# A change to a kernel

A Trainium2 kernel in raw Bass. Each change is traced through the code before it is run; then its result is given, and at the end why.

## The inputs

From the reference program:

~~~python
D_MODEL = 1024
BATCH = 1
SEQ = 1024
DEPTH = 1
MEM_LEN = 256
ROPE_THETA = 10000.0
MAX_POS_OFFSET = 1024
RET_HEADS = 4
RET_DK = 64
RET_DV = 64
RET_CHUNK = 128
RET_W = RET_HEADS * RET_DV
SGU_GROUPS = 4
SGU_DIM = 64
SGU_CHUNK = 128
SGU_W = SGU_GROUPS * SGU_DIM
MLA_HEADS = 8
MLA_Q_RANK = 256
MLA_KV_RANK = 128
MLA_NOPE = 64
MLA_ROPE = 32
MLA_V = 64
MLA_W = MLA_HEADS * MLA_V
ATTN_BLOCK = 128
D_MIX = RET_W + SGU_W + MLA_W
IN_COLS = 4 * RET_W + 2 * SGU_W + MLA_Q_RANK + MLA_KV_RANK + MLA_ROPE
XA_HEADS = 4
XA_DIM = 128
XA_W = XA_HEADS * XA_DIM
N_EXPERTS = 16
N_GROUPS = 4
EXPERTS_PER_GROUP = N_EXPERTS // N_GROUPS
TOP_K = 2
D_EXPERT = 256
DEEPNORM_ALPHA = (2 * DEPTH) ** 0.25
DEEPNORM_BETA = (8 * DEPTH) ** -0.25
LN_EPS = 1e-5
kernel_name = 'hybrid_retention_sgu_mla_moe'
~~~

The reference program's inputs, by name, type and shape:

~~~text
x: float32 [1, 1024, 1024]
mem: float32 [1, 256, 1024]
positions: int32 [1, 1024]
w_in: float32 [1, 1024, 1952]
w_out: float32 [1, 1024, 1024]
sgu_ln_g: float32 [1, 256]
sgu_ln_b: float32 [1, 256]
sgu_w: float32 [1, 4, 128, 128]
sgu_b: float32 [1, 4, 128]
mla_q_norm_g: float32 [1, 256]
mla_w_uq: float32 [1, 256, 768]
mla_kv_norm_g: float32 [1, 128]
mla_w_ukv: float32 [1, 128, 1024]
xa_wq: float32 [1, 1024, 512]
xa_wk: float32 [1, 1024, 512]
xa_wv: float32 [1, 1024, 512]
xa_wo: float32 [1, 512, 1024]
ln_mix_g: float32 [1, 1024]
ln_mix_b: float32 [1, 1024]
ln_xa_g: float32 [1, 1024]
ln_xa_b: float32 [1, 1024]
ln_moe_g: float32 [1, 1024]
ln_moe_b: float32 [1, 1024]
router_w: float32 [1024, 16]
router_bias: float32 [16]
expert_w_gate: float32 [1, 16, 1024, 256]
expert_w_up: float32 [1, 16, 1024, 256]
expert_w_down: float32 [1, 16, 256, 1024]
~~~

## The kernel

This version passes the check below. Parts that the changes do not touch are left out, as marked.

~~~python
import math
import concourse.bass as bass
import numpy as np
from concourse import mybir
f32 = mybir.dt.float32
f32r = mybir.dt.float32r
i32 = mybir.dt.int32
bf16 = mybir.dt.bfloat16
ACT = mybir.ActivationFunctionType
ALU = mybir.AluOpType
AX = mybir.AxisListType
P = 128
S, D = 1024, 1024
NT = S // P
KD = D // P
MEM = 256
# ... lines 17 to 20 left out
MH, NOPE, ROPE, MV = 8, 64, 32, 64
MQ = NOPE + ROPE
QR, KVR = 256, 128
MW = MH * MV
XH, XD = 4, 128
# ... lines 26 to 38 left out
CH_QK, CH_VG, CH_UV, CH_LAT = range(4)
# ... lines 40 to 42 left out
C_ID, C_MASK, C_DEC, C_QDEC, C_INNER, C_ST, C_FREQ, C_TRI = 0, 128, 256, 768, 1024, 1280, 1282, 1346
# ... lines 44 to 47 left out
def constants():
# ... lines 49 to 53 left out
    for h in range(RH):
# ... lines 55 to 58 left out
        rows = slice(RD * (h % 2), RD * (h % 2) + RD)
# ... lines 60 to 69 left out
    def at(name, kib, shape, dt=f32):
        return nc.alloc_sbuf_tensor_at(name, shape, dt, offset=SBUF_BASE + int(kib * 1024))
    return at
def over(ap, shape):
    return ap.broadcast_to(shape)
def project(nc, k):
    at, A = k.at, k.dram
# ... lines 77 to 101 left out
    EARLY, LATE = slice(0, HALF), slice(HALF, S)
# ... lines 103 to 119 left out
    with nc.psum_tensor("unit_ps", [P, 4, 512], f32) as ps, \
            nc.Block() as block:
        units = [(c, t) for c in (CH_QK, CH_LAT, CH_UV, CH_VG) for t in range(NT)]
        order = [CH_QK, CH_LAT, CH_UV, CH_VG]
        BANKS = 4
        def slice_free(eng, c, s):
            if c and s < KD - 1:
                eng.wait_ge(w_slice_used, (c - 1) * (KD - 1) + s + 1)
            elif c:
                eng.wait_ge(unit_summed, c * NT)
        def next_slices(u, split_w):
# ... lines 131 to 134 left out
            elif c and u % NT == 0:
                split_w(c, KD - 1)
        @block.sync
        def _(sp):
            for c in range(4):
# ... lines 140 to 155 left out
                if c == 0:
                    sp.dma_start(gsg[:], over(A["sgu_ln_g"], [P, SW])).then_inc(norm_loaded, 16)
                    sp.dma_start(bsg[:], over(A["sgu_ln_b"], [P, SW])).then_inc(norm_loaded, 16)
# ... lines 159 to 167 left out
        def _(act):
# ... lines 169 to 190 left out
            for u, (c, t) in enumerate(units):
# ... lines 192 to 194 left out
                if c == CH_VG:
# ... lines 196 to 198 left out
                    act.activation(xraw[:, t % 2, 0:RW], ps[:, b, RW:2 * RW], ACT.Tanh, scale=0.5).then_inc(act_part, 1)
                elif c == CH_UV:
                    act.activation(k.su[:, t, :], ps[:, b, 0:SW], ACT.Copy).then_inc(act_part, 1)
                elif c == CH_LAT:
# ... lines 203 to 208 left out
        def _(pe):
            def part(u, s):
                c, t = units[u]
# ... lines 212 to 223 left out
                elif t == NT - 1:
# ... lines 225 to 229 left out
            for u in range(BANKS, len(units)):
# ... lines 231 to 234 left out
        def _(dve):
# ... lines 236 to 246 left out
            def reduce_angles(s):
# ... lines 248 to 251 left out
                if s == 2:
# ... lines 253 to 255 left out
                    link(dve.tensor_tensor(ang[:], over(posf[:, :, None], [P, NT, NF]), over(freq, [P, NT, NF]), ALU.mult))
                elif s == 3:
                    link(dve.tensor_scalar(turns[:], ang[:], 1.0 / (2 * math.pi), magic, ALU.mult, ALU.add))
                    link(dve.tensor_scalar(turns[:], turns[:], magic, None, ALU.subtract))
                elif s in (4, 5):
                    for part in ((p1, p2) if s == 4 else (p3,)):
                        link(dve.scalar_tensor_tensor(ang[:], turns[:], -part, ang[:], ALU.mult, ALU.add))
                elif s == 6:
# ... lines 264 to 267 left out
            def prepare_weights():
# ... lines 269 to 273 left out
                dve.tensor_tensor(k.wsg[:], k.wsg[:], over(k.cst[:, None, C_TRI:C_TRI + P], [P, SG, P]), ALU.mult)\
# ... lines 275 to 291 left out
            for u, (c, t) in enumerate(units):
# ... lines 293 to 302 left out
                if c == CH_QK:
                    x = ps[:, b, :].rearrange("p (g f) -> p g f", f=32)
                    cb, sb_ = over(k.cos[:, t:t + 1, 0:32], [P, 16, 32]), over(k.sin[:, t:t + 1, 0:32], [P, 16, 32])
# ... lines 306 to 312 left out
                elif c == CH_LAT:
# ... lines 314 to 323 left out
                elif c == CH_UV:
# ... lines 325 to 357 left out
def prepare(nc, k):
    at, A, cst = k.at, k.dram, k.cst
# ... lines 360 to 370 left out
    qtok = at("q_tok", 89, [P, 2, MH, MQ])
    ta = at("mla_rope_a", 95, [P, MH, ROPE])
    tb = at("mla_rope_b", 96, [P, MH, ROPE])
    kd = at("ret_kd", 97, [P, 2, RH, RD])
    on = at("ret_on", 99, [P, RH, RD])
    ident = cst[:, C_ID:C_ID + P]
# ... lines 377 to 404 left out
    with nc.psum_tensor("banks2", [P, 8, 512], f32) as ps, \
# ... lines 406 to 415 left out
        def _(pe):
            def latents_T(t):
                if t:
                    pe.wait_ge(kr_copied, t)
                pe.transpose(ps[:, 0, 0:P], k.cq[:, t, 0:P], ident)
                pe.transpose(ps[:, 0, P:2 * P], k.cq[:, t, P:2 * P], ident)
                pe.transpose(ps[:, 0, 2 * P:3 * P], k.ckv[:, t, :], ident)
                pe.transpose(ps[0:ROPE, 0, 3 * P:4 * P], k.kr[:, t, :], ident).then_inc(lat_t, 1)
            def ret_T(t):
                if t:
                    pe.wait_ge(qk_copied, t)
                for j in range(4):
                    last = pe.transpose(ps[:, 1, j * P:(j + 1) * P], k.qk[:, t, j * P:(j + 1) * P], ident)
# ... lines 429 to 431 left out
            for t in range(NT):
# ... lines 433 to 439 left out
                pe.matmul(ps[:, 2, :], lat[:, b, QR:QR + KVR], wukv[:, MW:2 * MW], start=True, stop=True).then_inc(v_sum, 1)
# ... lines 441 to 444 left out
                for h in (0, 2, 1, 3):
                    r = slice(RD * (h % 2), RD * (h % 2) + RD)
# ... lines 447 to 484 left out
                for h in range(MH):
                    last = pe.transpose(ps[0:MQ, 3 + h // 4, (h % 4) * P:(h % 4 + 1) * P], qtok[:, b, h, :], ident)
                last.then_inc(q_t, 1)
        @block.scalar
        def _(act):
# ... lines 490 to 497 left out
            for t in range(NT):
                tok = slice(t * P, (t + 1) * P)
# ... lines 500 to 508 left out
                for j in range(2):
                    act.activation(k.kT[0:NOPE, j:MH:2, tok],
# ... lines 511 to 513 left out
                for j in range(2 if t + 1 < NT else 1):
                    act.activation(k.qT[0:MQ, t, 4 * j:4 * j + 4, :],
                                   ps[0:MQ, 3 + j, :].rearrange("p (h t) -> p h t", t=P), ACT.Copy, scale=MLA_SCALE)\
                       .then_inc(qT_copied, 1)
        @block.vector
        def _(dve):
# ... lines 520 to 525 left out
            for t in range(NT):
                b = t % 2
                tok = slice(t * P, (t + 1) * P)
                dve.wait_ge(lat_copied, t + 1)
                dve.tensor_copy(k.kT[NOPE:MQ, :, tok], over(ps[0:ROPE, 0:1, 3 * P:4 * P], [ROPE, MH, P]))\
# ... lines 531 to 543 left out
                for j in range(2):
                    cb, sb_ = (over(z[:, t:t + 1, 32:64], [P, 4, ROPE]) for z in (k.cos, k.sin))
# ... lines 546 to 559 left out
                for g in range(SG):
                    dve.scalar_tensor_tensor(k.mixA[:, t, RW + g * SD:RW + (g + 1) * SD], ps[:, 7, RW + g * SD:RW + (g + 1) * SD],
                                             sgb[:, g:g + 1], k.su[:, t, g * SD:(g + 1) * SD], ALU.add, ALU.mult)
                if t + 1 < NT:
                    dve.wait_ge(kv_sum, t + 1)
                    for h in range(RH):
                        r = slice(RD * (h % 2), RD * (h % 2) + RD)
# ... lines 567 to 576 left out
                    link(dve.scalar_tensor_tensor(k.mixA[:, t, 0:RW], on[:].rearrange("p h d -> p (h d)"), 0.5, k.sg[:, t, :],
# ... lines 578 to 582 left out
        @block.gpsimd
        def _(pool):
            chain = [0]
            def link(ins):
                chain[0] += 1
                ins.then_inc(pool_chain, 1)
                pool.wait_ge(pool_chain, chain[0])
            link(pool.memset(half4[:], -0.5))
            for t in range(NT):
                if t >= 2:
                    pool.wait_ge(kv_sum, t - 1)
                if t + 1 < NT:
                    pool.tensor_tensor(kd[:, t % 2].rearrange("p h d -> p (h d)"), k.qk[:, t, RW:2 * RW],
                                       cst[:, C_INNER:C_INNER + RW], ALU.mult).then_inc(kd_made, 1)
                pool.wait_ge(var_ready, t + 1)
                link(pool.tensor_scalar(ve4[:, :, None], mv4[:, :, 1:2], EPS, None, ALU.add))
# ... lines 599 to 605 stand in the diff
    wraw = k.w_out_raw
    whi = at("wo_hi", 105, [P, KD, D], f32r)
    wlo = at("wo_lo", 137, [P, KD, D], f32r)
    g = at("ln1_g", 30, [P, D])
    b = at("ln1_b", 34, [P, D])
    st = at("ln1_st", 201.625, [P, 2, 6])
    mv = at("ln1_mv", 201.6875, [P, 2, 2])
    rs = at("ln1_rs", 201.75, [P, 2])
    half = at("ln1_half", 201.875, [P, 1])
    ident = cst[:, C_ID:C_ID + P]
    x1 = k.x1
    tmp = at("ln1_tmp", 202, [P, D])
    memT = k.memT
# ... lines 619 to 625 stand in the diff
    x_late_loaded = k.sem("x_late_loaded")
    scored, pv_done, (probs_copied, probs_all), o_taken, gated = (done[n] for n in ("scored", "values", "probs_copied", "taken", "gated"))
    tps = sps
    acc = others
    k.mix_last = acc[NT % 2][:].rearrange("p j c -> p (j c)"), g, b, summed, taken
    class Mix:
        @staticmethod
        def sync(sp):
            def tokens(t, there):
                sp.dma_start(x1[:, t, 0:D], A["x"][t * P:(t + 1) * P, :]).then_inc(there, 16)
            sp.wait_ge(*scored)
            sp.dma_start(g[:], over(A["ln_mix_g"], [P, D])).then_inc(loaded, 16)
            sp.dma_start(b[:], over(A["ln_mix_b"], [P, D])).then_inc(loaded, 16)
            sp.wait_ge(*pv_done)
            for t in (0, 1, 2, 5):
                tokens(t, loaded)
            sp.wait_ge(keys_sum, XH - KEYS_EARLY)
            for t in (3, 4, 6, 7):
                tokens(t, x_late_loaded)
            for s in range(KD):
                sp.dma_start(k.wv[:, s, :], A["xa_wv"][s * P:(s + 1) * P, :]).then_inc(k.wv_loaded, 16)
            sp.wait_ge(mix_t, NT)
            sp.dma_start(k.wq_raw[:], A["xa_wq"].rearrange("(s p) n -> p s n", p=P)).then_inc(k.wq_loaded, 16)
        @staticmethod
        def turn(pe, t):
            if t == 0:
                pe.wait_ge(gated, 1)
                pe.wait_ge(keys_taken, 1)
# ... lines 654 to 663 stand in the diff
            pe.wait_ge(k.mem_loaded, 16 * (1 + XH - KEYS_EARLY))
            for s in range(KD):
                last = pe.matmul(sps[:, 0, 0, 0:MEM], k.wk_late[0][:, s, :], k.memT[:, s, :], start=(s == 0), stop=(s == KD - 1))
            last.then_inc(keys_sum, 1)
        @staticmethod
        def tensor(pe):
            Mix.turn(pe, 1)
            for copied in probs_copied:
                pe.wait_ge(copied, probs_all)
            for s in range(KD):
                last = pe.matmul(acc[0][:, 0, 0:MEM], k.wk_late[1][:, s, :], k.memT[:, s, :], start=(s == 0), stop=(s == KD - 1))
            last.then_inc(keys_sum, 1)
            for t in range(NT):
                if 2 <= t + 1 < NT:
                    Mix.turn(pe, t + 1)
                if t == 1:
                    pe.wait_ge(keys_taken, XH - KEYS_EARLY)
                pe.wait_ge(m_lo, t + 1)
                if t == 0:
                    pe.wait_ge(o_taken, NT)
                if t >= 2:
                    pe.wait_ge(taken, t - 1)
                for s in range(KD):
                    if t == 0:
                        pe.wait_ge(w_lo, s + 1)
                    hi, lo = mhi[:, t % 2, s, :], mlo[:, t % 2, s, :]
                    for j in range(2):
                        o, c = acc[(t + 1) % 2][:, j, :], slice(512 * j, 512 * j + 512)
                        pe.matmul(o, hi, whi[:, s, c], start=(s == 0), stop=False)
                        pe.matmul(o, hi, wlo[:, s, c], start=False, stop=False)
                        last = pe.matmul(o, lo, whi[:, s, c], start=False, stop=(s == KD - 1))
                last.then_inc(summed, 1)
        @staticmethod
        def split_high(act, s):
            if s == 0:
                act.wait_ge(*scored)
                act.wait_ge(k.w_out_loaded, 16 * KD)
            act.activation(whi[:, s, :], wraw[:, s, :], ACT.Copy).then_inc(w_hi, 1)
# ... lines 702 to 708 stand in the diff
                    act.wait_ge(*pv_done)
                act.activation(mhi[:, t % 2].rearrange("p s c -> p (s c)"), tps[:, t % 2].rearrange("p j c -> p (j c)"), ACT.Copy)\
                   .then_inc(m_hi, 1)
                if t == 0:
                    for s in range(3, KD):
                        Mix.split_high(act, s)
        @staticmethod
        def key_out(dve, u):
            dve.wait_ge(keys_sum, u + 1)
            src = acc[0][:, 0, 0:MEM] if u else sps[:, 0, 0, 0:MEM]
            dve.tensor_copy(k.xkT[:, KEYS_EARLY + u, :], src).then_inc(keys_taken, 1)
        @staticmethod
# ... lines 721 to 726 stand in the diff
            dve.tensor_tensor(mlo[:, t % 2].rearrange("p s c -> p (s c)"), tps[:, t % 2].rearrange("p j c -> p (j c)"),
                              mhi[:, t % 2].rearrange("p s c -> p (s c)").bitcast(f32), ALU.subtract).then_inc(m_lo, 1)
        @staticmethod
        def vector(dve):
            chain = [0]
            def link(ins):
                chain[0] += 1
                ins.then_inc(dve_chain, 1)
                dve.wait_ge(dve_chain, chain[0])
            def norm(t):
                dve.wait_ge(rstd_ready, t + 1)
                link(dve.scalar_tensor_tensor(tmp[:], x1[:, t, 0:D], mv[:, t % 2, 0:1], g[:], ALU.subtract, ALU.mult))
                link(dve.scalar_tensor_tensor(x1[:, t, 0:D], tmp[:], rs[:, t % 2:t % 2 + 1], b[:], ALU.mult, ALU.add))
            for s in range(2, KD):
                Mix.split_low(dve, s)
                if s == 3:
# ... lines 743 to 748 stand in the diff
                dve.wait_ge(summed, t + 1)
                dve.scalar_tensor_tensor(x1[:, t, 0:D], x1[:, t, 0:D], ALPHA, acc[(t + 1) % 2][:].rearrange("p j c -> p (j c)"), ALU.mult, ALU.add)\
                   .then_inc(taken, 1)
                dve.wait_ge(taken, t + 1)
                for j in range(2):
                    last = dve.bn_stats(st[:, j, :], x1[:, t, 512 * j:512 * j + 512])
                link(last)
                dve.bn_aggr(mv[:, t % 2, :], st[:].rearrange("p j c -> p (j c)")).then_inc(var_ready, 1)
                if t:
                    norm(t - 1)
            norm(NT - 2)
        @staticmethod
        def gpsimd(pool):
            chain = [0]
            def link(ins):
# ... lines 764 to 771 stand in the diff
    return Mix
def attend(nc, k):
    at, A, cst = k.at, k.dram, k.cst
    prob = at("prob", 12, [P, 2, 2, 4 * P])
    probT = at("prob_T", 20, [P, 2, 2, 4 * P])
    nmx = at("neg_max", 28, [P, 2, 2])
    rsum = at("row_sum", 28.0625, [P, NT, MH])
    rinv = at("row_inv", 28.5, [P, NT, MH])
    zeros = at("zeros", 185, [P, ROW])
    k_hi = at("k_hi", 30, [P, MH, S], f32r)
    q_hi = at("q_hi", 189.25, [P, 2, MH, P], f32r)
    k_lo = at("k_lo", 105, [P, MH, S], f32r)
    q_lo = at("q_lo", 137, [P, NT, MH, P], f32r)
    SPLIT = 3
    ident = cst[:, C_ID:C_ID + P]
    units = [(i, h) for i in range(NT) for h in range(0, MH, 2 if i < 4 else 1)]
    older = len(k.used)
    scored = k.sem("scored")
    max_ready = k.sem("max_ready")
    exps = k.sem("exps")
    p_t = k.sem("p_t")
    pT_copied = k.sem("pT_copied")
    pT_copied_act = k.sem("pT_copied_act")
    pv_done = k.sem("pv_done")
    o_taken = k.sem("o_taken")
    dve_chain, zeroed = k.sem("chain3"), k.sem("zeroed")
    ret_normed, ret_gated = k.sem("ret_normed"), k.sem("ret_gated")
    keys_sum, keys_taken = k.sem("early_keys_sum"), k.sem("early_keys_taken")
    k_hi_made, q_hi_made, q_lo_made, k_lo_made, k_old_lo_made = (
        k.sem(n) for n in ("k_hi_made", "q_hi_made", "q_lo_made", "k_lo_made", "k_old_lo_made"))
    on, mv4, rs4, ret_ps = k.ret_last
    nc.clear_and_free_semaphores([s for s in k.used[:older] if s is not k.ret_rstd_ready and s is not k.early_loaded])
    with nc.psum_tensor("s_ps", [P, 2, 2, 512], f32) as sps, \
# ... lines 805 to 811 stand in the diff
            sp.wait_ge(zeroed, 1)
            for t in range(SLOTS // P):
                sp.dma_start(k.xs_dram[t * P:(t + 1) * P, :], zeros[:]).then_inc(k.rows_zeroed, 16)
                sp.dma_start(k.z_dram[t * P:(t + 1) * P, :], zeros[:, 0:D]).then_inc(k.rows_zeroed, 16)
            sp.wait_ge(keys_taken, KEYS_EARLY)
            sp.dma_start(k.memT[:], A["memT"].rearrange("(s p) n -> p s n", p=P)).then_inc(k.mem_loaded, 16)
            sp.wait_ge(k.rows_zeroed, 16 * 2 * (SLOTS // P))
            wk = A["xa_wk"].rearrange("(s p) n -> p s n", p=P)
            for h in range(KEYS_EARLY, XH):
                sp.dma_start(k.wk_late[h - KEYS_EARLY][:], wk[:, :, h * XD:(h + 1) * XD]).then_inc(k.mem_loaded, 16)
            for s in range(KD):
                sp.wait_ge(scored, units.index((s + 1, 0)) if s + 1 < NT else len(units))
                sp.dma_start(k.w_out_raw[:, s, :], A["w_out"][s * P:(s + 1) * P, :]).then_inc(k.w_out_loaded, 16)
            mix.sync(sp)
        def parts(u):
            i, h = units[u]
            return [(h, 0, i + 1), (h + 1, 0, i + 1)] if i < 4 else [(h, 0, 4), (h, 4, i + 1)]
        @block.tensor
        def _(pe):
            def scores(u):
                i = units[u][0]
# ... lines 833 to 836 left out
                if i == SPLIT:
                    pe.wait_ge(k_old_lo_made, units[u][1] // 2 + 1)
                if i >= SPLIT and units[u][1] == 0:
                    pe.wait_ge(q_lo_made, i - SPLIT + 1)
                    pe.wait_ge(k_lo_made, i - SPLIT + 1)
                for j, (h, a, z) in enumerate(parts(u)):
                    out, keys = sps[:, u % 2, j, 0:(z - a) * P], slice(a * P, z * P)
                    if i < SPLIT:
                        last = pe.matmul(out, k.qT[0:MQ, i, h, :], k.kT[0:MQ, h, keys], start=True, stop=True)
                    else:
                        pe.matmul(out, q_hi[0:MQ, i % 2, h, :], k_hi[0:MQ, h, keys], start=True, stop=False)
                        pe.matmul(out, q_hi[0:MQ, i % 2, h, :], k_lo[0:MQ, h, keys], start=False, stop=False)
                        last = pe.matmul(out, q_lo[0:MQ, i, h, :], k_hi[0:MQ, h, keys], start=False, stop=True)
                last.then_inc(scored, 1)
            def turn(u):
                pe.wait_ge(exps, 2 * (u + 1))
                for j, (h, a, z) in enumerate(parts(u)):
                    if u:
                        pe.wait_ge(pT_copied if j == 0 else pT_copied_act, u)
                    for m in range(z - a):
                        last = pe.transpose(tps[:, j, m * P:(m + 1) * P], prob[:, u % 2, j, m * P:(m + 1) * P], ident)
# ... lines 858 to 874 stand in the diff
                else:
                    pe.wait_ge(exps, 2 * h)
                for s in range(KD):
                    last = pe.matmul(sps[:, 1 - h, 0, 0:MEM], k.wk_early[h][:, s, :], k.mem_early[:, s, :], start=(s == 0), stop=(s == KD - 1))
                last.then_inc(keys_sum, 1)
            n = len(units)
            scores(0)
            early_keys(0)
            turn(0)
            scores(1)
            early_keys(1)
# ... lines 886 to 900 stand in the diff
            def keys_high(t):
                if t == 0:
                    act.wait_ge(ret_gated, 1)
                    act.wait_ge(keys_taken, KEYS_EARLY)
                tok = slice(t * P, (t + 1) * P)
                act.activation(k_hi[0:MQ, :, tok], k.kT[0:MQ, :, tok], ACT.Copy).then_inc(k_hi_made, 1)
            def queries_high(t):
                if t - 2 >= SPLIT:
                    act.wait_ge(scored, units.index((t - 1, 0)))
                act.activation(q_hi[0:MQ, t % 2], k.qT[0:MQ, t], ACT.Copy).then_inc(q_hi_made, 1)
            early = {3: 0, 4: 1, 5: 2, 7: SPLIT}
            for u in range(len(units) + 1):
                if u < len(units):
                    i, h = units[u]
                    act.wait_ge(max_ready, u + 1)
                    if u >= 2:
                        act.wait_ge(p_t, 2 * (u - 1))
                    if i < 4:
                        for j in range(2):
                            act.activation(prob[:, u % 2, j, 0:(i + 1) * P], sps[:, u % 2, j, 0:(i + 1) * P], ACT.Exp,
                                           bias=nmx[:, u % 2, j:j + 1], accum_out=rsum[:, i, h + j:h + j + 1]).then_inc(exps, 1)
                    else:
                        act.activation(prob[:, u % 2].rearrange("p j n -> p (j n)")[:, 0:(i + 1) * P],
                                       sps[:, u % 2].rearrange("p j n -> p (j n)")[:, 0:(i + 1) * P], ACT.Exp,
                                       bias=nmx[:, u % 2, 0:1], accum_out=rsum[:, i, h:h + 1]).then_inc(exps, 2)
                if u == len(units):
                    for s in range(3):
                        mix.split_high(act, s)
                if u >= 1:
                    v = u - 1
                    _, a, z = parts(v)[1]
                    act.wait_ge(p_t, 2 * (v + 1))
                    if v >= 2:
                        act.wait_ge(pv_done, v - 1)
                    act.activation(probT[:, v % 2, 1, 0:(z - a) * P], tps[:, 1, 0:(z - a) * P], ACT.Copy).then_inc(pT_copied_act, 1)
                if u < KEYS_EARLY:
                    act.wait_ge(keys_sum, u + 1)
                    act.activation(k.xkT[:, u, :], sps[:, 1 - u, 0, 0:MEM], ACT.Copy).then_inc(keys_taken, 1)
                if u in early:
                    keys_high(early[u])
                if u == 8:
                    queries_high(SPLIT)
                if u < len(units) and SPLIT <= units[u][0] < NT - 1:
                    if units[u][1] == 2:
                        keys_high(units[u][0] + 1)
                    if units[u][1] == 4:
                        queries_high(units[u][0] + 1)
            mix.scalar(act)
        @block.vector
        def _(dve):
            chain = [0]
            def link(ins):
                chain[0] += 1
                ins.then_inc(dve_chain, 1)
                dve.wait_ge(dve_chain, chain[0])
# ... lines 956 to 964 stand in the diff
                    last = dve.tensor_scalar(on[:, h, :], ret_ps[:, 7, h * RD:(h + 1) * RD], mv4[:, h, 0:1], rs4[:, h:h + 1],
                                             ALU.subtract, ALU.mult)
                last.then_inc(ret_normed, 1)
                dve.wait_ge(ret_normed, 1)
                dve.scalar_tensor_tensor(k.mixA[:, NT - 1, 0:RW], on[:].rearrange("p h d -> p (h d)"), 0.5, k.sg[:, NT - 1, :],
                                         ALU.mult, ALU.mult).then_inc(ret_gated, 1)
            for u in range(len(units) + 1):
                if u == 2:
                    end_retention()
                if u < len(units):
                    i, h = units[u]
                    dve.wait_ge(scored, u + 1)
                    s = sps[:, u % 2].rearrange("p j n -> p (j n)")
                    d = sps[:, u % 2, :, i * P:(i + 1) * P] if i < 4 else s[:, None, i * P:(i + 1) * P]
                    link(dve.tensor_tensor(d, d, over(cst[:, None, C_MASK:C_MASK + P], [P, d.shape[1], P]), ALU.add))
                    if u >= 2:
                        dve.wait_ge(exps, 2 * (u - 1))
                    if i < 4:
                        dve.tensor_reduce(nmx[:, u % 2, :], sps[:, u % 2, :, 0:(i + 1) * P], AX.X, ALU.max, negate=True).then_inc(max_ready, 1)
                    else:
                        dve.tensor_reduce(nmx[:, u % 2, 0:1], s[:, 0:(i + 1) * P], AX.X, ALU.max, negate=True).then_inc(max_ready, 1)
                if u == len(units):
                    mix.key_out(dve, 0)
                    mix.split_low(dve, 0)
                if u >= 1:
                    v = u - 1
                    _, a, z = parts(v)[0]
                    dve.wait_ge(p_t, 2 * v + 1)
                    if v >= 2:
                        dve.wait_ge(pv_done, v - 1)
# ... lines 995 to 1000 stand in the diff
            mix.vector(dve)
        @block.gpsimd
        def _(pool):
            def keys_low(t):
                pool.wait_ge(k_hi_made, t + 1)
                tok = slice(t * P, (t + 1) * P)
                pool.tensor_tensor(k_lo[0:MQ, :, tok], k.kT[0:MQ, :, tok], k_hi[0:MQ, :, tok].bitcast(f32), ALU.subtract)\
                    .then_inc(k_lo_made, 1)
            def queries_low(t):
                pool.wait_ge(q_hi_made, t - SPLIT + 1)
                pool.tensor_tensor(q_lo[0:MQ, t], k.qT[0:MQ, t], q_hi[0:MQ, t % 2].bitcast(f32), ALU.subtract)\
                    .then_inc(q_lo_made, 1)
            pool.memset(zeros[:], 0.0).then_inc(zeroed, 1)
            pool.wait_ge(k_hi_made, SPLIT)
            for h in range(0, MH, 2):
                pool.wait_ge(scored, units.index((SPLIT - 1, h)) + 1)
                heads, tok = slice(h, h + 2), slice(0, SPLIT * P)
# ... lines 1018 to 1026 left out
            mix.gpsimd(pool)
def cross_attend(nc, k):
    at, A, cst = k.at, k.dram, k.cst
# ... lines 1030 to 1033 left out
    mix_var, mix_rstd, mix_normed = k.sem("last_mix_var"), k.sem("last_mix_rstd"), k.sem("last_mix_normed")
# ... lines 1035 to 1040 left out
    probT = at("xprobT", 62, [P, XH * 2, P])
# ... lines 1042 to 1056 left out
    rinv = at("xrow_inv", 202.125, [P, XH])
# ... lines 1058 to 1085 left out
    ident = cst[:, C_ID:C_ID + P]
# ... lines 1087 to 1090 left out
    scored, maxed, exps, scaled = k.sem("xscored"), k.sem("xmaxed"), k.sem("xexps"), k.sem("xscaled")
# ... lines 1092 to 1099 left out
    with nc.psum_tensor("x_tps", [P, 2, 512], f32) as tps, nc.psum_tensor("x_qps", [P, 512], f32) as qps, \
            nc.psum_tensor("x_sps", [P, 2, 512], f32) as sps, nc.psum_tensor("x_ops", [P, 512], f32) as ops, \
            nc.psum_tensor("x_acc", [P, 2, 512], f32) as acc, nc.Block(no_gpsimd_drain=True) as block:
        place_ps = [sps[:, 0, 0:4 * NE], qps[:, 128:128 + 2 * NE], qps[:, 192:192 + 2 * NE]]
        first_ps = [sps[:, 0, 0:2 * CAP], sps[:, 1, 0:2 * CAP], ops[:, 0:2 * CAP], acc[:, 0, 0:2 * CAP]]
        @block.sync
        def _(sp):
# ... lines 1107 to 1110 left out
            sp.dma_start(rb[:], over(A["router_bias"], [P, NE])).then_inc(loaded, 16)
            sp.wait_ge(v_sum, 2)
            sp.dma_start(g[:], over(A["ln_xa_g"], [P, D])).then_inc(loaded, 16)
            sp.dma_start(b[:], over(A["ln_xa_b"], [P, D])).then_inc(loaded, 16)
            sp.wait_ge(w_lo, XH)
            sp.dma_start(k.e_dn[:], A["w_dn"][0].rearrange("s p n -> p s n")).then_inc(k.dn_loaded, 16)
            sp.dma_start(k.g3[:], over(A["ln_moe_g"], [P, D])).then_inc(k.gains_loaded, 16)
            sp.dma_start(k.b3[:], over(A["ln_moe_b"], [P, D])).then_inc(k.gains_loaded, 16)
# ... lines 1119 to 1122 left out
        def _(pe):
            def turn(t):
# ... lines 1125 to 1128 left out
                if t == NT - 1:
                    pe.wait_ge(mix_normed, 1)
                for j in range(KD):
                    last = pe.transpose(tps[:, j // 4, (j % 4) * P:(j % 4 + 1) * P], x1[:, t, j * P:(j + 1) * P], ident)
                last.then_inc(x_t, 1)
            def queries(t, parts):
                if parts[0] == 0:
# ... lines 1136 to 1140 left out
                for s in parts:
# ... lines 1142 to 1146 left out
                if parts[-1] == KD - 1:
                    last.then_inc(q_sum, 1)
            def turn_queries(t):
                pe.wait_ge(q_taken, t + 1)
                for h in range(XH):
                    last = pe.transpose(qps[:, h * P:(h + 1) * P], qtok[:, h * P:(h + 1) * P], ident)
                last.then_inc(q_t, 1)
            def scores(t):
# ... lines 1155 to 1159 left out
                for h in range(XH):
                    last = pe.matmul(sps[:, h // 2, (h % 2) * MEM:(h % 2 + 1) * MEM], qT[:, h, :], k.xkT[:, h, :], start=True, stop=True)
                last.then_inc(scored, 1)
            def turn_probs(t):
                pe.wait_ge(scaled, t + 1)
                pe.wait_ge(x_lo, t + 2 if t + 1 < NT else NT)
                for j in range(2 * XH):
                    last = pe.transpose(tps[:, j // 4, (j % 4) * P:(j % 4 + 1) * P],
                                        prob[:, j // 2, (j % 2) * P:(j % 2 + 1) * P], ident)
                last.then_inc(p_t, 1)
            def values(t):
                pe.wait_ge(pT_taken, t + 1)
                if t == 0:
                    pe.wait_ge(v_taken, 2)
                if t:
                    pe.wait_ge(o_lo, t)
                for h in range(XH):
                    for m in range(2):
                        last = pe.matmul(ops[:, h * P:(h + 1) * P], k.xv[:, m, h * XD:(h + 1) * XD], probT[:, 2 * h + m, :],
                                         start=(m == 0), stop=(m == 1))
                last.then_inc(o_sum, 1)
            def turn_x2(t):
# ... lines 1182 to 1185 left out
                for j in range(KD):
                    last = pe.transpose(tps[:, j // 4, (j % 4) * P:(j % 4 + 1) * P], x1[:, t, j * P:(j + 1) * P], ident)
# ... lines 1188 to 1198 left out
            def place(n):
# ... lines 1200 to 1208 left out
                for t in range(hi - 1):
                    first = max(t + 1, lo)
                    last = pe.matmul(o[:, NE * (first - lo):NE * (hi - lo)], ones[:],
                                     over(sel_b[:, t:t + 1, :], [P, hi - first, NE]), start=False, stop=(t == hi - 2))
                last.then_inc(placed, 1)
            def outputs(t):
# ... lines 1215 to 1220 left out
                for s in range(XH):
                    for j in range(2):
                        o, c = acc[:, j, :], slice(512 * j, 512 * j + 512)
# ... lines 1224 to 1238 left out
            def memory_values(m, parts=range(KD)):
                pe.wait_ge(k.wv_loaded, 16 * KD)
                for s in parts:
                    last = pe.matmul(acc[:, m, :], k.memT[:, s, m * P:(m + 1) * P], k.wv[:, s, :], start=(s == 0), stop=(s == KD - 1))
                if parts[-1] == KD - 1:
# ... lines 1244 to 1246 left out
            for t in range(NT + 1):
# ... lines 1248 to 1253 left out
                if t:
                    values(t - 1)
# ... lines 1256 to 1261 left out
                elif t < 3:
# ... lines 1263 to 1297 left out
        def _(act):
            def x_high(t):
# ... lines 1300 to 1302 left out
                act.activation(xhi[:].rearrange(flat), tps[:].rearrange(flat), ACT.Copy).then_inc(x_hi, 1)
            def copy_x2(t):
# ... lines 1305 to 1307 left out
                act.activation(x2T[:].rearrange("p s c -> p (s c)"), tps[:].rearrange(flat), ACT.Copy).then_inc(x2_copied, 1)
            def negated(t):
                act.wait_ge(logit, t + 1)
                act.activation(neg_exp[:, t, :], qps[:, 0:NE], ACT.Exp, scale=-1.0).then_inc(neg_done, 1)
# ... lines 1312 to 1315 left out
            for t in range(NT + 1):
                if t:
# ... lines 1318 to 1320 left out
                    act.activation(probT[:].rearrange(flat), tps[:].rearrange(flat), ACT.Copy).then_inc(pT_taken, 1)
                if t < NT:
                    act.wait_ge(q_sum, t + 1)
                    act.activation(qtok[:], qps[:], ACT.Copy, scale=XA_SCALE).then_inc(q_taken, 1)
                if t:
# ... lines 1326 to 1328 left out
                    act.activation(ohi[:].rearrange(flat), ops[:], ACT.Copy).then_inc(o_hi, 1)
# ... lines 1330 to 1334 left out
                if t < NT:
# ... lines 1336 to 1338 left out
                    for h in range(XH):
                        act.activation(prob[:, h, :], sps[:, h // 2, (h % 2) * MEM:(h % 2 + 1) * MEM], ACT.Exp,
# ... lines 1341 to 1356 left out
        def _(dve):
# ... lines 1358 to 1362 left out
            def x_rest(t):
                dve.wait_ge(x_hi, t + 1)
                dve.tensor_tensor(xlo[:].rearrange(flat), tps[:].rearrange(flat), xhi[:].rearrange(flat).bitcast(f32), ALU.subtract)\
# ... lines 1366 to 1381 left out
            def rank_of(out, b, v):
                n = v.shape[1]
                for j in range(4):
                    if j < 3:
                        last = dve.tensor_tensor(b[:, j, :, j + 1:4], over(v[:, :, j:j + 1], [P, n, 3 - j]), v[:, :, j + 1:4], ALU.is_ge)
                    if j:
                        last = dve.tensor_tensor(b[:, j, :, 0:j], over(v[:, :, j:j + 1], [P, n, j]), v[:, :, 0:j], ALU.is_gt)
                link(last)
                link(dve.tensor_reduce(out, b.rearrange("p j n i -> p n i j"), AX.X, ALU.add))
            def rank_experts(n):
                lo, hi = BATCHES[n]
                t = slice(lo, hi)
# ... lines 1394 to 1396 left out
                link(dve.tensor_tensor(bia[:, t, :], score[:, t, :], over(rb[:, None, :], [P, hi - lo, NE]), ALU.add))
# ... lines 1398 to 1404 left out
            def choose(n):
                lo, hi = BATCHES[n]
                t = slice(lo, hi)
                rank_of(best[:, t, :], gbeats[:, :, t, :], gsum[:, t, :])
                link(dve.tensor_scalar(best[:, t, :], best[:, t, :], 1.0, None, ALU.is_lt))
                link(dve.tensor_tensor(sel[:, t, :].rearrange("p t (g e) -> p (t g) e", e=EG), rank[:, t].rearrange("p t g e -> p (t g) e"),
                                       over(best[:, t, :].rearrange("p t g -> p (t g)")[:, :, None], [P, NG * (hi - lo), EG]), ALU.mult))
# ... lines 1412 to 1416 left out
                dve.tensor_tensor(x1[:, t, D:D + NE].rearrange("p t (e g) -> p t g e", g=NG), gate[:, t, :].rearrange("p t (g e) -> p t g e", e=EG),
                                  over(den[:, t][:, :, None, None], [P, hi - lo, NG, EG]), ALU.mult).then_inc(weights_made, 1)
            def number(n):
                lo, hi = BATCHES[n]
                t = slice(lo, hi)
# ... lines 1422 to 1424 left out
                link(dve.tensor_tensor(val[:, t, :], at_row, over(base[:].rearrange("p g e -> p (g e)")[:, None, :], [P, hi - lo, NE]), ALU.add))
# ... lines 1426 to 1454 left out
            dve.scalar_tensor_tensor(last, tmp[:], mix_rs[:], mix_b[:], ALU.mult, ALU.add).then_inc(mix_normed, 1)
            dve.wait_ge(mix_normed, 1)
            take_values(0)
            for t in range(NT + 1):
                if t:
                    dve.wait_ge(o_hi, t)
                    dve.tensor_tensor(olo[:].rearrange(flat), ops[:], ohi[:].rearrange(flat).bitcast(f32), ALU.subtract)\
                       .then_inc(o_lo, 1)
                if t < NT:
                    dve.wait_ge(scored, t + 1)
                    for j in range(2):
                        last = dve.tensor_reduce(nmx[:, 2 * j:2 * j + 2], sps[:, j, :].rearrange("p (h m) -> p h m", m=MEM), AX.X, ALU.max, negate=True)
# ... lines 1467 to 1471 left out
                if t < NT:
                    dve.wait_ge(exps, XH * (t + 1))
                    link(dve.reciprocal(rinv[:], rsum[:]))
                    dve.tensor_tensor(prob[:], prob[:], over(rinv[:, :, None], [P, XH, MEM]), ALU.mult).then_inc(scaled, 1)
# ... lines 1476 to 1507 left out
        def _(pool):
# ... lines 1509 to 1524 left out
            imprecise = dict(allow_small_or_imprecise_dtypes=True)
# ... lines 1526 to 1544 left out
def experts(nc, k):
    at, A, cst = k.at, k.dram, k.cst
# ... lines 1547 to 1573 left out
    ident = cst[:, C_ID:C_ID + P]
# ... lines 1575 to 1604 left out
    with nc.psum_tensor("rowsT_ps", [P, 3, 512], f32) as tps, nc.psum_tensor("h_ps", [P, 2, 512], f32) as hps, \
            nc.psum_tensor("y_ps", [P, 3, 512], f32) as yps, nc.Block(no_gpsimd_drain=True) as block:
# ... lines 1607 to 1636 left out
        def _(pool):
# ... lines 1638 to 1644 left out
            imprecise = dict(allow_small_or_imprecise_dtypes=True)
# ... lines 1646 to 1685 left out
            def finish_last(g_):
                hold(out_made, g_(2, 2))
                for c in range(2):
                    r = slice(0, ROWS[c])
# ... lines 1690 to 1701 left out
        def _(pe):
            def turn(b, n):
                pe.wait_ge(rows_loaded[b], n)
                for s in range(KD):
                    pe.transpose(tps[:, s // 4, (s % 4) * P:(s % 4 + 1) * P], rows[b][:, 0, s * P:(s + 1) * P], ident)
                for s in range(KD):
                    last = pe.transpose(tps[:, 2, s * B1:(s + 1) * B1], rows[b][0:B1, 1, s * P:(s + 1) * P], ident[0:B1, 0:B1])
# ... lines 1709 to 1712 left out
            def step(n, h, g_, e, b):
# ... lines 1714 to 1716 left out
                for m in range(2):
                    pe.wait_ge(hmul, n(2, m + 1))
                    for gu in range(2):
                        w = slice(gu * DE + m * P, gu * DE + (m + 1) * P)
# ... lines 1721 to 1748 left out
        def _(act):
            k.any_over["act"] = act.value_load(k.over_flag[0:1, 0:1], min_val=0, max_val=2 * S)
            def rows_over():
                for j in range(2):
                    act.activation(xT[:, 4 * j:4 * j + 4, 0:P], tps[:, j, :].rearrange("p (s c) -> p s c", c=P), ACT.Copy)
                act.activation(xT[:, :, P:CAP], tps[:, 2, 0:KD * B1].rearrange("p (s c) -> p s c", c=B1), ACT.Copy).then_inc(x_done, 1)
# ... lines 1755 to 1786 left out
        def _(dve):
# ... lines 1788 to 1795 left out
            def place(n, b):
                dve.wait_ge(high_known, n)
                dve.tensor_tensor(where[:], rows[b][:, :, R_LOW:R_LOW + 2], over(is_high[:, b, :, None], [P, 2, 2]), ALU.mult).then_inc(placed_at, 1)
            def put_out(n, blocks=range(2)):
                dve.wait_ge(rstd_made, n(1, 1))
                dve.wait_ge(out_free, n(1, 1))
                for c in blocks:
                    r = slice(0, ROWS[c])
                    dve.scalar_tensor_tensor(o[c][:], tmp[c][:], rs[r, c:c + 1], b_[r, :], ALU.mult, ALU.add).then_inc(out_made, 1)
            def mean(c, n):
                r = slice(0, ROWS[c])
                dve.wait_ge(z_made, n(4, 2 * c + 6))
                dve.scalar_tensor_tensor(nmean[r, c:c + 1], zsum[r, c, 0:1], zsum[r, c, 1:2], share[r, :], ALU.add, ALU.mult).then_inc(mean_made, 1)
            def centre(c, g_):
                r = slice(0, ROWS[c])
# ... lines 1811 to 1826 left out
            def step(n, h, g_, e, b):
# ... lines 1828 to 1846 left out
                for u, (c, j) in enumerate(UNITS):
                    r, f = slice(0, ROWS[c]), slice(512 * j, 512 * j + 512)
# ... lines 1849 to 1855 left out
                if last:
                    mean(1, n)
                    centre(1, g_)
                    for c in range(2):
                        r = slice(0, ROWS[c])
# ... lines 1861 to 1878 left out
def overflow(nc, k):
    at, A, cst = k.at, k.dram, k.cst
# ... lines 1881 to 1888 left out
    ident = cst[:, C_ID:C_ID + P]
# ... lines 1890 to 1907 left out
    with nc.psum_tensor("ovT_ps", [P, 2, 512], f32) as tps, nc.psum_tensor("ov_h_ps", [P, 512], f32) as hps, \
            nc.psum_tensor("ov_y_ps", [P, 2, 512], f32) as yps, nc.Block(no_gpsimd_drain=True) as block:
        @block.sync
        def _(sp):
            with sp.If(k.any_over["sp"] > 0):
# ... lines 1913 to 1916 left out
                sp.dma_start(g[:], over(A["ln_moe_g"], [P, D])).then_inc(gains, 16)
                sp.dma_start(b_[:], over(A["ln_moe_b"], [P, D])).then_inc(gains, 16)
# ... lines 1919 to 1937 left out
        def _(pe):
            with pe.If(k.any_over["pe"] > 0):
                for t in range(NT):
                    if t:
                        pe.wait_ge(copied, t)
                    for s in range(KD):
                        last = pe.transpose(tps[:, s // 4, (s % 4) * P:(s % 4 + 1) * P], x2[:, t, s * P:(s + 1) * P], ident)
# ... lines 1945 to 1964 left out
        def _(act):
            with act.If(k.any_over["act"] > 0):
                def tile(n, e, t):
# ... lines 1968 to 1972 left out
                    act.activation(ysb[:], yps[:].rearrange("p j c -> p (j c)"), ACT.Copy, scale=wgt[:]).then_inc(y_out, 1)
                over_all(act, lambda e: None, tile)
        @block.vector
        def _(dve):
            with dve.If(k.any_over["dve"] > 0):
                for t in range(NT):
                    dve.wait_ge(turned, t + 1)
                    dve.tensor_copy(xT[:, t].rearrange("p s c -> p (s c)"), tps[:].rearrange("p j c -> p (j c)")).then_inc(copied, 1)
# ... lines 1981 to 2012 left out
def program(nc, A, upto=99):
    k = Shared()
    k.dram = A
    k.at = at = placer(nc)
    k.sem = nc.alloc_semaphore
# ... lines 2018 to 2028 left out
    k.mixA = at("mix_ret_sgu", 73, [P, NT, RW + SW])
    k.mixB = at("mix_mla", 89, [P, NT, MW])
    k.kT = at("mla_kT", 105, [P, MH, S])
    k.qT = at("mla_qT", 137, [P, NT, MH, P])
    k.v = at("mla_v", 169, [P, NT, MW])
    k.w_out_raw, k.w_out_loaded = at("w_out_raw", 137, [P, KD, D]), k.sem("w_out_loaded")
    k.wuq = at("w_uq", 192, [P, QR // P, MH * MQ])
    k.wukv = at("w_ukv", 198, [P, 2 * MW])
# ... lines 2037 to 2045 left out
    k.wq_raw, k.wq_loaded = at("wq_raw", 89, [P, KD, XW]), k.sem("wq_loaded")
# ... lines 2047 to 2066 left out
    for i, f in enumerate(phases[:upto]):
        def sem(name):
            used.append(nc.alloc_semaphore(name))
            return used[-1]
        k.sem, k.used = sem, used
        f(nc, k)
    return k
def layouts(x, mem, positions, w_in, w_out, sgu_ln_g, sgu_ln_b, sgu_w, sgu_b,
# ... lines 2075 to 2089 left out
    kv = mla_w_ukv[0].reshape(KVR, MH, 2, NOPE)
    a["w_ukv"] = c(kv.transpose(0, 2, 1, 3).reshape(KVR, 2 * MW))
# ... lines 2092 to 2112 left out
~~~

## The check

Each version is built for the chip and then run in the instruction-level simulator with its race detector on. The run must end, and the outputs must be finite and agree with the reference within bounds. A version can fail by a data race, a semaphore race, a deadlock, NaN or inf, wrong values, a read of memory that it has not written, or a refusal by the build. The simulator fills memory that was never written with NaN and refuses most reads of bytes that still belong to an earlier tile.

## Change 1, to the kernel above

~~~diff
--- before.py
+++ after.py
@@ -599,7 +599,7 @@
                 if t:
                     pool.wait_ge(out_taken, t)
                 pool.tensor_tensor(rs4[:], ve4[:], half4[:], ALU.pow).then_inc(rstd_ready, 1)
-def mix_out(nc, k, sps, others, done):
+def mix_out(nc, k, sps, others, rinv, done):
     at, A, cst = k.at, k.dram, k.cst
     mhi = at("mixT_hi", 12, [P, 2, KD, P], f32r)
     mlo = at("mixT_lo", 20, [P, 2, KD, P], f32r)
@@ -619,7 +619,9 @@
     keys_sum, keys_taken = k.sem("keys_sum"), k.sem("keys_taken")
     loaded = k.sem("x_gains_loaded")
     w_hi, w_lo = k.sem("wo_hi_done"), k.sem("wo_lo_done")
-    mix_t, m_hi, m_lo = k.sem("mix_t"), k.sem("mix_hi"), k.sem("mix_lo")
+    wide = [at("row_inv_wide_even", 70, [P, MW]), at("row_inv_wide_odd", 10, [P, MW])]
+    wide_made = k.sem("row_inv_wide_made")
+    mix_t, m_normed, m_hi, m_lo = k.sem("mix_t"), k.sem("mix_normed"), k.sem("mix_hi"), k.sem("mix_lo")
     summed, taken = k.sem("mix_summed"), k.sem("mix_taken")
     var_ready, rstd_ready = k.sem("ln1_var"), k.sem("ln1_rstd")
     dve_chain, pool_chain = k.sem("chain4"), k.sem("pool_chain4")
@@ -654,10 +656,11 @@
             if t >= 2:
                 pe.wait_ge(m_lo, t - 1)
             pe.wait_ge(o_taken, t + 1)
-            for j in range(KD):
-                src = k.mixA if j < 4 else k.mixB
-                last = pe.transpose(tps[:, t % 2, j // 4, (j % 4) * P:(j % 4 + 1) * P],
-                                    src[:, t, (j % 4) * P:(j % 4 + 1) * P], ident)
+            pe.wait_ge(wide_made, t + 1)
+            for j in range(4):
+                pe.transpose(tps[:, t % 2, 0, j * P:(j + 1) * P], k.mixA[:, t, j * P:(j + 1) * P], ident)
+            for j in range(4):
+                last = pe.transpose(tps[:, t % 2, 1, j * P:(j + 1) * P], wide[t % 2][:, j * P:(j + 1) * P], ident)
             last.then_inc(mix_t, 1)
         @staticmethod
         def first_key(pe):
@@ -702,7 +705,7 @@
         @staticmethod
         def scalar(act):
             for t in range(NT):
-                act.wait_ge(mix_t, t + 1)
+                act.wait_ge(m_normed, t + 1)
                 if t >= 2:
                     act.wait_ge(summed, t - 1)
                 if t == 0:
@@ -721,6 +724,10 @@
         def split_low(dve, s):
             dve.wait_ge(w_hi, s + 1)
             dve.tensor_tensor(wlo[:, s, :], wraw[:, s, :], whi[:, s, :].bitcast(f32), ALU.subtract).then_inc(w_lo, 1)
+        @staticmethod
+        def scale(dve, t):
+            dve.wait_ge(mix_t, t + 1)
+            dve.tensor_tensor(tps[:, t % 2, 1, :], k.mixB[:, t, :], tps[:, t % 2, 1, :], ALU.mult).then_inc(m_normed, 1)
         @staticmethod
         def rest(dve, t):
             dve.wait_ge(m_hi, t + 1)
@@ -743,6 +750,7 @@
                     Mix.key_out(dve, 1)
             dve.wait_ge(loaded, 96)
             for t in range(NT - 1):
+                Mix.scale(dve, t + 1)
                 Mix.rest(dve, t + 1)
                 if t == 3:
                     dve.wait_ge(x_late_loaded, 64)
@@ -764,8 +772,18 @@
                 chain[0] += 1
                 ins.then_inc(pool_chain, 1)
                 pool.wait_ge(pool_chain, chain[0])
+            def widen(t):
+                pool.wait_ge(o_taken, t + 1)
+                if t >= 2:
+                    pool.wait_ge(mix_t, t - 1)
+                pool.tensor_copy(wide[t % 2][:].rearrange("p (h d) -> p h d", d=MV), over(rinv[:, t, :, None], [P, MH, MV])).then_inc(wide_made, 1)
+            widen(0)
+            widen(1)
             link(pool.memset(half[:], -0.5))
+            widen(2)
             for t in range(NT - 1):
+                if t + 3 < NT:
+                    widen(t + 3)
                 pool.wait_ge(var_ready, t + 1)
                 link(pool.tensor_scalar(mv[:, t % 2, 1:2], mv[:, t % 2, 1:2], EPS, None, ALU.add))
                 pool.tensor_tensor(rs[:, t % 2:t % 2 + 1], mv[:, t % 2, 1:2], half[:], ALU.pow).then_inc(rstd_ready, 1)
@@ -805,7 +823,7 @@
             nc.psum_tensor("t_ps", [P, 2, 512], f32) as tps, \
             nc.psum_tensor("o_ps", [P, 2, 512], f32) as ops, \
             nc.Block() as block:
-        mix = mix_out(nc, k, sps, (tps, ops), dict(scored=(scored, len(units)), values=(pv_done, len(units)), probs_copied=((pT_copied, pT_copied_act), len(units)),
+        mix = mix_out(nc, k, sps, (tps, ops), rinv, dict(scored=(scored, len(units)), values=(pv_done, len(units)), probs_copied=((pT_copied, pT_copied_act), len(units)),
                                                    taken=o_taken, gated=ret_gated))
         @block.sync
         def _(sp):
@@ -858,17 +876,20 @@
                     last.then_inc(p_t, 1)
             def values(u):
                 i, h0 = units[u]
-                pe.wait_ge(pT_copied, u + 1)
-                pe.wait_ge(pT_copied_act, u + 1)
+                n = 1 if i < 4 else 2
+                pe.wait_ge(pT_copied, u + n)
+                pe.wait_ge(pT_copied_act, u + n)
                 if h0 == 0 and i >= 2:
                     pe.wait_ge(o_taken, i - 1)
                 if u == units.index((1, 0)):
                     pe.wait_ge(ret_normed, 1)
-                for j, (h, a, z) in enumerate(parts(u)):
-                    for m in range(a, z):
-                        last = pe.matmul(ops[:, i % 2, h * MV:(h + 1) * MV], probT[:, u % 2, j, (m - a) * P:(m - a + 1) * P],
-                                         k.v[:, m, h * MV:(h + 1) * MV], start=(m == 0), stop=(m == i))
-                last.then_inc(pv_done, 1)
+                for m in range(i + 1):
+                    for h in (h0, h0 + 1):
+                        r = slice(MV * (h % 2), MV * (h % 2) + MV)
+                        src = probT[:, u % 2, h - h0, m * P:(m + 1) * P] if n == 1 else probT[:, (u + h - h0) % 2, m // 4, (m % 4) * P:(m % 4 + 1) * P]
+                        last = pe.matmul(ops[r, i % 2, (h // 2) * P:(h // 2 + 1) * P], k.v[:, m, h * MV:(h + 1) * MV], src,
+                                         start=(m == 0), stop=(m == i))
+                last.then_inc(pv_done, n)
             def early_keys(h):
                 if h == 0:
                     pe.wait_ge(k.early_loaded, 16 * (1 + KEYS_EARLY))
@@ -886,15 +907,18 @@
             values(0)
             turn(1)
             scores(2)
+            one = units.index((4, 0))
             for u in range(3, n):
                 scores(u)
-                values(u - 2)
+                if u - 2 < one:
+                    values(u - 2)
+                elif u % 2:
+                    values(u - 3)
                 turn(u - 1)
             mix.first_key(pe)
-            values(n - 2)
             turn(n - 1)
             mix.turn(pe, 0)
-            values(n - 1)
+            values(n - 2)
             mix.tensor(pe)
         @block.scalar
         def _(act):
@@ -956,9 +980,7 @@
             def take(i):
                 dve.wait_ge(pv_done, units.index((i + 1, 0)) if i + 1 < NT else len(units))
                 link(dve.reciprocal(rinv[:, i, :], rsum[:, i, :]))
-                dve.tensor_tensor(k.mixB[:, i, :].rearrange("p (h d) -> p h d", d=MV),
-                                  ops[:, i % 2, :].rearrange("p (h d) -> p h d", d=MV),
-                                  over(rinv[:, i, :, None], [P, MH, MV]), ALU.mult).then_inc(o_taken, 1)
+                dve.tensor_copy(k.mixB[:, i, :], ops[:, i % 2, :]).then_inc(o_taken, 1)
             def end_retention():
                 dve.wait_ge(k.ret_rstd_ready, NT)
                 for h in range(RH):
@@ -995,6 +1017,7 @@
                     dve.tensor_copy(probT[:, v % 2, 0, 0:(z - a) * P], tps[:, 0, 0:(z - a) * P]).then_inc(pT_copied, 1)
                     if units[v][0] and v == units.index((units[v][0], 0)) + 1:
                         take(units[v][0] - 1)
+            mix.scale(dve, 0)
             mix.split_low(dve, 1)
             mix.rest(dve, 0)
             take(NT - 1)
~~~

### Trace

**Step 1. The hunks in order.**
- `mix_out` gains a parameter `rinv`.
- `wide` adds two [P, 512] f32 tiles at 70 and 10 KiB, with semaphores `wide_made` and `m_normed`.
- `Mix.turn` transposes four `mixA` blocks to `tps[:, t % 2, 0]` and four `wide` blocks to `tps[:, t % 2, 1]`. It no longer reads `mixB`.
- `scalar` waits for `m_normed` in place of `mix_t`.
- The new `Mix.scale` multiplies `mixB[:, t]` into PSUM `tps[:, t % 2, 1]`.
- The Vector loop calls `scale(t + 1)` before `rest(t + 1)`.
- Pool gains `widen`, eight times.
- The call passes `rinv`.
- `values` handles head pairs, writes transposed outputs to `ops`, and increments `pv_done` by `n`.
- The PE schedule runs pairs from `one` on, and the tail changes.
- `take` copies `ops` to `mixB` unscaled.
- `mix.scale(dve, 0)` is added after the Vector unit loop.

**Step 2. Is the new layout right?** `values` uses `k.v[:, m, h * MV:(h + 1) * MV]` as the stationary operand and a probT block as the moving one. The result is [64 features, 128 queries], at partitions `r` = 64·(h % 2) and columns (h // 2)·128. `mixB[:, i]` therefore holds feature chunk j in columns 128j to 128j+127, with feature on partition and token on column. `widen` fills `wide[token, 64h + d] = rinv[token, h]`, and its transpose puts rinv[token, h] at the same place. The product matches the old transposed, normalized chunk, so the numbers agree.

**Step 3. Do the interleaved accumulation groups clear each other?** The loop has m outside and h inside, so groups h0 and h0+1 are open together in bank i % 2. One writes partitions 0–63 and the other 64–127. The Trainium skill's PSUM page says that the clear covers the bank times only the quadrants written, and that groups in different quadrants of a bank are independent. Earlier heads in the same quadrants are already finished, and the clear leaves data alone. This holds.

**Step 4. The PE schedule.** Four units for each of i = 0..3 give `one` = 16, and n = 16 + 32 = 48.
- u = 17 runs `values(15)`; u = 18 runs none; u = 19 runs `values(16)`, which waits `pT_copied` ≥ 18.
- Copy 17 needs `pv_done` ≥ 16, given by `values(15)`, and `turn(17)`, issued at u = 18. So `values(16)` can go, and `pv_done` becomes 18.
- Copy 18 overwrites slot 0 and waits `pv_done` ≥ 17, met only by that 18. Copy 19 waits for 18 and is met too.
- Middle: `take(4)` at v = 25 waits `pv_done` ≥ 24. `values(22)` at u = 25 gives 24.
- Last: u = 47 runs `values(44)`, giving 46. Copy 47 needs 46, then `values(46)` needs both copies at 48 and gives 48.

The dropped `values(n - 2)` before `turn(n - 1)` leaves nothing waiting. `first_key` reuses `sps[:, 0, 0]` after `turn(46)` waited for `exps` 94. Scores lines 833–836 are left out.

**Step 5. Can Pool, PE and Vector wait on each other?** `turn(0)` needs `wide_made` 1, and `widen(0)` needs only `o_taken` 1. `widen(2)` needs `mix_t` 1. In Pool trip t = 0, `widen(3)` needs `mix_t` 2, from `turn(1)` at the start of `Mix.tensor`. In trip 4, `widen(7)` needs `mix_t` 6 from `turn(5)`, which needs `wide_made` 6 (`widen(5)`, trip 2) and `m_lo` 4. Vector's `norm(t - 1)` needs `rstd_ready` t, from Pool trip t − 1, whose `widen(t + 2)` needs `turn(t)`, already behind Vector's own `scale(t)`. No cycle appears.

**Step 6. Operands of `scale` and `widen`.** `scale` has one SBUF input and one PSUM input, with fp32 output to PSUM, which is allowed for the Vector engine. `widen` runs on Pool with SBUF operands only. `rinv[:, t]` is written by a linked reciprocal before the `o_taken` increment for which Pool waits. Writing `mixB[:, t]` precedes `scale(t)` through `o_taken`, the PE's wait and `mix_t`. ScalarE reads `tps` after `m_normed`, and `turn(t + 2)` reuses the slot after `m_lo`. These are ordered.

**Step 7. The bytes at 70 and 10 KiB.** Placements of several `Shared` tiles are left out, so overlap of `wide` with them cannot be settled. The visible attend and mix tiles (12–28.75, 30–62, 73–105, 105–169, 169–185, 185–197.25, 201.625–206 KiB) do not cover either tile.

**Step 8. Who now reads `mixB` last, and what overwrites it?** The placements are `k.mixB = at("mix_mla", 89, [P, NT, MW])`, which is 8 · 512 · 4 = 16 KiB, so 89–105, and `at("wq_raw", 89, [P, KD, XW])`, also 8 · 512 · 4 = 16 KiB at 89–105. They are the same bytes exactly. `Mix.sync` ends with `sp.wait_ge(mix_t, NT)` and then `sp.dma_start(k.wq_raw[:], ...)`.

Before the change the reader was PE's transpose, whose last instruction increments `mix_t`, so `mix_t` = 8 meant that `mixB` was finished with. After it, `turn(7)` reads only `mixA` and `wide[1]`, then increments `mix_t` to 8. The read of `mixB[:, 7, :]` (103–105 KiB) is in `scale(7)`, which itself begins with `dve.wait_ge(mix_t, t + 1)`, that is `mix_t` ≥ 8. One increment releases both the DMA write of 89–105 and the Vector read of 103–105.

**Step 9. Does another wait of the sync queue close it?** Its earlier waits in `Mix.sync` are `scored`, `pv_done` and `keys_sum` ≥ `XH - KEYS_EARLY`, all met before `turn(7)`. The `wv` loads between them have no wait on `m_normed`, `m_hi` or `m_lo`. `scale(7)` increments only `m_normed`, which only ScalarE waits for. Nothing orders the two. As for `scale(6)`, `turn(7)` waits `m_lo` ≥ 6, so only the rests of tiles 0–5 are sure to be finished when `mix_t` reaches 8. `scale(6)` precedes `rest(6)`, so its read of `mixB[:, 6]` is likewise not ordered by that wait.

**Step 10. Weighing.** Layout, accumulation, the pair schedule and the semaphore counts close. The unseen tiles around `wide` remain unknown. The `wq_raw` load against `scale(7)` is unordered on every schedule, whatever the timing, because the write's only guard is the increment that also starts the read. If the DMA landed first the values would be wrong, but the race detector reports the missing order itself. The forecast is a data race on SBUF 89–105 KiB between the `wq_raw` DMA and the Vector read of `mixB`.

Verdict before the run: it fails with a data race (chance of passing: 4 in 100).

### Result

The version failed with a data race.

~~~text
RaceCondition: Single-core race (core 0)
WRITE(wq_raw_80) without proper synchronization with prior op READ(mix_mla_61) which is DVE instruction #647, but this WRITE is only synchronized with DVE instructions through #640. The current op is SDMA packets on HWDGE queue of SP (qSPDynamicHW) engines 0,1,2,3,4,5,6,7,8,9,10,11,12,13,14,15 (#134 on engine 0).
Prior Instruction I-5373 : DVE TensorTensor wait:S[mix_t]>=7 out=[dt.float32@s_ps_set+512:[[2048, 128], [1, 512]]] in=[dt.float32@mix_mla_61_set+3072:[[4096, 128], [1, 512]], dt.float32@s_ps_set+512:[[2048, 128], [1, 512]]] op=AluOpType.mult  update:S[mix_normed]++1
Current Instruction I-2866 :  SP DMACopy wait:S[mix_t]>=8 out=[dt.float32@wq_raw_80_set:[[4096, 128], [512, 8], [1, 512]]] in=[dt.float32@xa_wq_set:[[512, 128], [65536, 8], [1, 512]]] queue=qSPDynamicHW mode=Copy oob_is_err=True cce_op=AluOpType.bypass single_packet=False ant_dge_precooked=True  update:S[wq_loaded]+=16
~~~

## Trying a fix

Steps 8 and 9 found this. DVE #647, waiting `mix_t` >= 7 and reading `mixB` at offset 3072 = 6 · 512, is `scale(6)`; the `wq_raw` DMA waits only `mix_t` >= 8. Waiting for `m_normed` at `NT` puts `scale(6)` and `scale(7)` before the write.

~~~diff
--- before.py
+++ after.py
@@ -647,5 +647,5 @@
             for s in range(KD):
                 sp.dma_start(k.wv[:, s, :], A["xa_wv"][s * P:(s + 1) * P, :]).then_inc(k.wv_loaded, 16)
-            sp.wait_ge(mix_t, NT)
+            sp.wait_ge(m_normed, NT)
             sp.dma_start(k.wq_raw[:], A["xa_wq"].rearrange("(s p) n -> p s n", p=P)).then_inc(k.wq_loaded, 16)
         @staticmethod
~~~

Each `scale` adds 1 to `m_normed`, so 8 needs all eight reads of `mixB` finished, and `scale(7)` itself waits `mix_t` >= 8, which keeps the old order too. No Vector step of this phase waits for `wq_loaded` in the printed lines, so no cycle appears. The remaining risk is a later conflict hidden by this one, such as the unseen tiles around `wide` or a rounding bound; the run had already come close to the end of the phase. Chance of passing: 88 in 100.

The patched version passed the check.

It was not run on a chip. The patch cures the fault: each of the eight `scale` calls adds 1 to `m_normed` when its read of `mixB` is done, so the load starts after all of them. It gives up only the overlap of the `wq_raw` load with the last reads of `mixB`, which was the fault itself, and no part of the change.

## Why change 1 failed

The deciding rule is that engines order each other only through semaphores, as the Trainium skill's architecture overview states: a write must wait for an increment made by the last read of its bytes, when that read is on another engine, or for an increment ordered after that read. Before the change `turn` itself transposed `mixB` and its last transpose incremented `mix_t`, so `sp.wait_ge(mix_t, NT)` covered every read. A chip could be harmed too: the load may overwrite 101–105 KiB before token tiles 6 and 7 are scaled (not run).

The trace in hindsight. Step 8 decided it, by matching the two 89 KiB placements and seeing that `mix_t` now starts the read of `mixB`. Step 9 added `scale(6)`, the read that the message names; step 10 put forward only `scale(7)`, equally unordered by the code. Recounted: 16 + 32 = 48 units, eight `widen` calls, `m_lo` >= 6 at `turn(7)`. Step 7 rested on left-out placements. The patched version passed with `wide` in the same place, so the check finds no conflict at 70 or 10 KiB, and the pair schedule and waits of steps 3 to 6 also ran there.

To carry over. When a change moves the last read of a buffer to another engine behind a semaphore, check every later write into the same bytes that still waits for the old semaphore: if it is issued by an engine other than the new reader's, it must wait for the increment made by the new reader, or for one that is ordered after that read.
